# Two transformer blocks: mLSTM, windowed attention, sparse mixer, feed-forward layers

A Trainium2 kernel in Tile, and a series of changes to it. Each change is traced through the code, then its result is given.

The kernel runs 256 tokens, as two tiles of 128, through two blocks of mixers, feed-forward layers and gated embeddings. Python code records each engine call in `Sched`, with each `glue` body as one PE operation, and `run` then picks an order by list scheduling over dependencies, priorities and slot counts per tag. For `mb` and `ma`, weights and activations are split into a high and a low part, and each product is three matmuls accumulated in a `ps` tile, which is one PSUM bank of 512 fp32 columns with 8 slots. Tiles rotate through tagged slots such as `h2` (14), `nat` (9) and `wh` (8). The semaphores are generated by the framework from the tiles that the emitted instructions access.

## The inputs

The reference program's inputs, by name, type and shape:

~~~text
x: float32 [1, 256, 1024]
p: float32 [2, 1, 256, 256]
positions: int32 [1, 256]
a_w_in: float32 [1, 1024, 3080]
a_b_igate: float32 [1, 4]
a_b_fgate: float32 [1, 4]
a_head_norm_g: float32 [1, 1024]
a_w_out: float32 [1, 1024, 1024]
kv_w: float32 [1024, 512]
kv_b: float32 [512]
b_w_q: float32 [1, 1024, 1024]
b_b_q: float32 [1, 1024]
b_sinks: float32 [1, 16]
b_w_o: float32 [1, 1024, 1024]
b_b_o: float32 [1, 1024]
mix_ln_g: float32 [2, 1024]
mix_ln_b: float32 [2, 1024]
mlp_w_up: float32 [2, 1024, 4096]
mlp_w_down: float32 [2, 4096, 1024]
mlp_ln_g: float32 [2, 1024]
mlp_ln_b: float32 [2, 1024]
ple_w_gate: float32 [2, 1024, 1024]
ple_b_gate: float32 [2, 1024]
ple_w_proj: float32 [2, 256, 1024]
p_2: float32 [1, 1, 256, 256]
ffn1_norm_2: float32 [1, 1024]
ffn1_wg_2: float32 [1, 1024, 2816]
ffn1_wu_2: float32 [1, 1024, 2816]
ffn1_wd_2: float32 [1, 2816, 1024]
mix_norm_2: float32 [1, 1024]
w_in_2: float32 [1, 1024, 2848]
b_forget_2: float32 [1, 8]
q_norm_nsa_2: float32 [1, 64]
k_norm_cmp_2: float32 [1, 64]
k_norm_slc_2: float32 [1, 64]
k_norm_win_2: float32 [1, 64]
cmp_pos_k_2: float32 [1, 32, 64]
cmp_pos_v_2: float32 [1, 32, 64]
cmp_k_w1_2: float32 [1, 2048, 256]
cmp_k_w2_2: float32 [1, 256, 64]
cmp_v_w1_2: float32 [1, 2048, 256]
cmp_v_w2_2: float32 [1, 256, 64]
q_norm_fox_2: float32 [1, 64]
k_norm_fox_2: float32 [1, 64]
out_norm_nsa_2: float32 [1, 512]
out_norm_fox_2: float32 [1, 512]
w_out_2: float32 [1, 1024, 1024]
ffn2_norm_2: float32 [1, 1024]
ffn2_wg_2: float32 [1, 1024, 2816]
ffn2_wu_2: float32 [1, 1024, 2816]
ffn2_wd_2: float32 [1, 2816, 1024]
ple_gate_norm_2: float32 [1, 1024]
ple_w_gate_2: float32 [1, 1024, 1024]
ple_w_proj_2: float32 [1, 256, 1024]
ple_norm_2: float32 [1, 1024]
~~~

## The kernel

This version passes the check below. Parts that the changes do not touch are left out, as marked.

~~~python
import heapq
import math
from contextlib import ExitStack, contextmanager
from itertools import chain
import numpy as np
import concourse.bass as bass
import concourse.tile as tile
from concourse import mybir
from concourse._compat import with_exitstack
F32 = mybir.dt.float32
F32R = mybir.dt.float32r
BF16 = mybir.dt.bfloat16
I32 = mybir.dt.int32
AF = mybir.ActivationFunctionType
ALU = mybir.AluOpType
AX = mybir.AxisListType
PSUM = bass.MemoryType.PSUM
SBUF = bass.MemoryType.SB
P = 128
D = 1024
S = 256
NT = 2
NKD = D // P
NEG = -1e30
LN_EPS = 1e-5
RMS_EPS = 1e-6
ALPHA = (2 * 2) ** 0.25
DK = 128
TAIL = 3
C_ID, C_PRV, C_CAU, C_MT = 0, 128, 256, 384
C_INV = 512
C_CS2 = 528
C_CMN = 592
C_CM1 = 624
C_REP = 656
C_BLK = 784
C_SEL = 792
C_PAIR = 794
C_GRP = 798
C_W = 800
def _tables():
# ... lines 42 to 49 left out
    t[:, C_INV:C_INV + 16] = np.tile(inv1, 2)[None, :]
    inv2 = np.power(np.float32(500000.0), -np.arange(0, 16, 2, dtype=np.float32) / np.float32(16)).astype(np.float32)
    for k in range(NT):
        pos = (k * P + r).astype(np.float32)
        ang = pos[:, None] * inv2[None, :]
        t[:, C_CS2 + 16 * k:C_CS2 + 16 * k + 16] = np.tile(np.cos(ang), 2)
        t[:, C_CS2 + 32 + 16 * k:C_CS2 + 48 + 16 * k] = np.tile(np.sin(ang), 2)
# ... lines 57 to 59 left out
    gn, hn = np.arange(32), np.arange(P)
    t[:32, C_REP:C_REP + P] = (gn[:, None] % 16 == hn[None, :] % 16) & (gn[:, None] // 16 == hn[None, :] // 64)
    t[:, C_BLK:C_BLK + 8] = (r[:, None] // 16) == np.arange(8)[None, :]
    row = (r % 64)[:, None]
# ... lines 64 to 67 left out
class _Engine:
    def __init__(self, sched, key, eng):
        self._s, self._key, self._eng = sched, key, eng
    def __getattr__(self, method):
        return lambda *a, **k: self._s.record(self._key, self._eng, method, a, k)
class _Op:
    __slots__ = ("eng", "call", "cost", "seq", "prio", "need", "users", "ready", "tiles", "table", "end", "dma", "alts", "cols")
ACT_SETS = {"Exp": "exp", "Tanh": "exp", "Sigmoid": "sig", "Silu": "silu", "Ln": "ln", "Sin": "trig"}
class Sched:
    LAT = 200.0
    DMA_LAT = 2000.0
    DMA_RATE = 345.0
    GRAIN = 64
    WINDOW = 900
    STEAL = 1500.0
    TICK = 10240 / 3
    SWITCH = 1500.0
    def __init__(self, tc):
        self.tc, nc = tc, tc.nc
        self.ops, self.off = [], 0.0
        self.tensor = _Engine(self, "PE", nc.tensor)
        self.vector = _Engine(self, "DVE", nc.vector)
        self.scalar = _Engine(self, "ACT", nc.scalar)
        self.gpsimd = _Engine(self, "POOL", nc.gpsimd)
        self.sync = _Engine(self, "SP", nc.sync)
        self.tag_of, self.bufs, self.reserve = {}, {}, {}
        self.order = {}
# ... lines 95 to 97 left out
    def tile(self, pool, shape, dtype, tag, name, bufs, reserve=None):
        t = pool.tile(shape, dtype, tag=tag, name=name, bufs=bufs)
        ap = t[tuple(slice(None) for _ in shape)]
        self.tag_of[ap.name] = tag
        self.bufs[tag], self.reserve[tag] = bufs, reserve
        return ap
    @contextmanager
    def glue(self, cost=None):
        self.held = []
        yield
        calls, self.held = self.held, None
        self.add("PE", calls, cost)
    def parts(self, ap):
# ... lines 111 to 119 left out
        return self.masks[key]
    def record(self, eng, obj, method, args, kw):
        if self.held is not None and eng == "PE":
            self.held.append((obj, method, args, kw))
            return None
        return self.add(eng, [(obj, method, args, kw)])
    def add(self, eng, calls, cost=None):
        op = _Op()
        op.eng, op.call, op.seq = eng, calls, len(self.ops)
# ... lines 129 to 166 left out
        return op
    def also(self, call, key, method, *args, **kw):
        obj = {"DVE": self.vector, "POOL": self.gpsimd, "ACT": self.scalar}[key]._eng
        alt = _Op()
        alt.eng, alt.dma, alt.table, alt.cols = key, None, None, 0.0
        c = (obj, method, args, kw)
        call.alts[key] = ([c], self.cost(alt, c))
    def cost(self, op, call):
# ... lines 175 to 188 left out
        if op.eng == "SP":
            op.dma = float(np.prod(out.shape)) * 4.0
            return 450.0
        n = size(out)
        src = [a for a in list(args) + list(kw.values()) if isinstance(a, bass.AP) and a is not out]
        psum = any(a.space == PSUM for a in src)
        if op.eng == "ACT":
            if method == "activation":
                op.table = ACT_SETS.get(args[2].name)
            extra = sum(isinstance(kw.get(k), bass.AP) for k in ("bias", "scale", "accum_out"))
            return n / 1.2 + (51 if psum else 93) + 93 * extra
        if op.eng == "POOL":
            return 230 + 165.0 * n if kw.get("op") == ALU.pow else 100 + (1.8 if method == "tensor_tensor" else 0.9) * n
        if method in ("tensor_reduce", "bn_stats"):
            return size(src[0]) / 0.96 + 68
        if method == "tensor_tensor_scan":
            return 2 * n / 0.96 + 68
        if method in ("tensor_copy", "tensor_scalar", "tensor_scalar_mul", "tensor_scalar_add") and not psum:
            return n * 0.52 + 65
        return n / 0.96 + 68
    def due_times(self):
        ops, at = self.ops, 0.0
        for o in ops:
            o.prio = at
            if o.eng == "PE":
                at += o.cost
            o.prio = at if o.eng != "PE" else at - o.cost
        after = {}
        touch = {}
        for o in ops:
            for t in o.tiles:
                if t in self.tag_of:
                    touch.setdefault(t, []).append(o.seq)
        for tag, seq in self.order.items():
            n = self.bufs[tag]
            for i in range(len(seq) - n):
                f = touch[seq[i + n]][0]
                for s in touch[seq[i]]:
                    if s < f:
                        after.setdefault(s, []).append(f)
        for o in reversed(ops):
            if o.eng != "PE" and o.users:
                o.prio = max(ops[u].prio for u in o.users)
            lat = self.LAT if o.dma is None else self.DMA_LAT + o.dma / self.DMA_RATE
            for u in o.users + after.get(o.seq, []):
                v = ops[u]
                o.prio = min(o.prio, v.prio - o.cost - (0.0 if v.eng == o.eng else lat))
    def run(self):
        ops = self.ops
        self.due_times()
        left = {}
        for o in ops:
            for t in o.tiles:
                if t in self.tag_of:
                    left[t] = left.get(t, 0) + 1
        free = {tag: [0.0] * n for tag, n in self.bufs.items()}
# ... lines 245 to 252 left out
        for tag, seq in self.order.items():
# ... lines 254 to 258 left out
            if max(need[tag]) > self.bufs[tag]:
                raise RuntimeError(f"{tag}: {max(need[tag])} slots of {self.bufs[tag]} at {seq[need[tag].index(max(need[tag]))]}")
        def fits(tag, ts):
            ms = [at_of[t] for t in ts]
            if len(free[tag]) < len(ms):
                return False
            later = ahead[tag] + ms
            return all(need[tag][i] + sum(h > i for h in later) <= self.bufs[tag] for i in range(nxt[tag], max(ms)))
        engs = ("PE", "ACT", "DVE", "POOL", "SP")
        at = {e: 0.0 for e in engs}
        avail = {e: [] for e in engs}
        future = {e: [] for e in engs}
        blocked = {}
        dma_at, table, order = 0.0, None, []
        tick = [self.TICK, 2.0, 0.0]
        parked, done, front = [], [False] * len(ops), 0
        def push(o):
            if o.seq > front + self.WINDOW:
                heapq.heappush(parked, (o.seq, o.seq))
            else:
                heapq.heappush(future[o.eng], (o.ready, o.prio, o.seq))
        for o in ops:
            if o.need == 0:
                push(o)
        todo = len(ops)
        while todo:
            best = None
            for e in engs:
                if avail[e]:
                    s = at[e]
                elif future[e]:
                    s = max(at[e], future[e][0][0])
                else:
                    continue
# ... lines 293 to 298 left out
            for x in ("POOL", "DVE", "ACT"):
                if at[x] > now or avail[x] or future[x] and future[x][0][0] <= now:
                    continue
                for src in ("DVE", "ACT"):
                    if src == x:
                        continue
                    wait = max(0.0, at[src] - now)
                    for p, s in sorted(avail[src]):
                        o = ops[s]
                        wait += o.cost
                        if x in o.alts and o.alts[x][1] + self.STEAL < wait and not any(t in self.tag_of and t not in held for t in o.tiles if t != o.call[0][2][0].name):
                            thief = (x, src, p, s)
                            break
# ... lines 312 to 375 left out
            end = now + cost
            at[e] = end
            if o.dma is not None:
                dma_at = max(dma_at, now + 100.0) + o.dma / self.DMA_RATE
                end = dma_at + self.DMA_LAT
            o.end = end
            order.append((now, s))
            todo -= 1
            done[s] = True
            while front < len(ops) and done[front]:
                front += 1
            while parked and parked[0][0] <= front + self.WINDOW:
                v = ops[heapq.heappop(parked)[1]]
                v.ready = max(v.ready, now)
                heapq.heappush(future[v.eng], (v.ready, v.prio, v.seq))
            for u in o.users:
                v = ops[u]
                v.ready = max(v.ready, end if v.eng == e and o.dma is None else end + self.LAT)
                v.need -= 1
                if v.need == 0:
                    push(v)
            for t in o.tiles:
                if t in left:
                    left[t] -= 1
                    if left[t] == 0:
                        tag = self.tag_of[t]
                        free[tag].append(end + self.LAT)
                        ahead[tag].remove(at_of[t])
                        for _, b in blocked.pop(tag, []):
                            ops[b].ready = max(ops[b].ready, now)
                            push(ops[b])
        self.makespan = max(o.end for o in ops); print("predicted", self.makespan)
        self.order_list = order
        with self.tc.manual_schedule():
# ... lines 410 to 412 left out
class XT:
    def __init__(self, hi, lo):
        self.hi, self.lo = hi, lo
    def st(self, k, t):
        c = slice(t * P, (t + 1) * P)
        return self.hi[:, k, c], self.lo[:, k, c]
    def mv(self, k):
        return self.hi[:, k, :], self.lo[:, k, :]
self_end = object()
class Block:
    def __init__(self, ctx, tc, A, out, dbg):
        self.nc, self.A, self.out, self.dbg = Sched(tc), A, out, dbg or {}
        self.n = 0
        pool = lambda name, **kw: ctx.enter_context(tc.tile_pool(name=name, bufs=1, **kw))
        self.cp, self.wp, self.xp, self.sp = pool("cp"), pool("wp"), pool("xp"), pool("sp")
        self.pp = pool("pp", space=PSUM)
    def nm(self, s):
        self.n += 1
        return f"{s}_{self.n}"
    def const(self, w, name, dtype=F32, p=P):
        return self.cp.tile([p, w], dtype, name=name)[:, :]
    def _t(self, pool, w, tag, dtype, bufs, reserve, p=P):
        return self.nc.tile(pool, [p, w], dtype, tag, self.nm(tag), bufs, reserve)
    def nat(self, dtype=F32, w=1024):
        return self._t(self.xp, 1024, "nat", dtype, 9, 2)[:, :w]
    def hT(self, dtype=F32, w=512):
        return self.h2(dtype, w)
    def h2(self, dtype=F32, w=512):
        return self._t(self.xp, 512, "h2", dtype, 14, 3)[:, :w]
    def ps(self):
        return self._t(self.pp, 512, "ps", F32, 8, 2)
    def sm(self, tag, w, dtype=F32, bufs=2, p=P):
        return self._t(self.sp, w, tag, dtype, bufs, None, p)
    def new_xT(self):
        hi = self._t(self.xp, NKD * S, "xh", F32R, 2, None)
        lo = self._t(self.xp, NKD * S, "xl", F32R, 2, None)
        r = lambda a: a.rearrange("p (k t) -> p k t", k=NKD)
        return XT(r(hi), r(lo))
    def bcast(self, src, w):
        t = self._t(self.xp, 1024, "bc", F32, 2, None)[:, :w]
        self.nc.sync.dma_start(t, src.partition_broadcast(P))
        return t
    def dump(self, key, t, ap):
        if key in self.dbg:
            self.nc.sync.dma_start(self.dbg[key][t * P:(t + 1) * P, :], ap)
    def wsplit(self, src, hi, lo):
        nc = self.nc
        nc.also(nc.scalar.copy(hi, src), "DVE", "tensor_copy", hi, src)
        b = hi.bitcast(F32)
        nc.also(nc.vector.tensor_sub(lo, src, b), "POOL", "tensor_tensor", lo, src, b, op=ALU.subtract)
    def wload(self, src, na, nb, gain=None):
        nc = self.nc
        per = max(1, 1024 // nb)
        state = []
        def load():
            raw = self._t(self.wp, 2048, "wr", F32, 3, None)
            raw = raw[:, :na * nb].rearrange("p (a b) -> p a b", a=na)
            o = 0
            for v in src if isinstance(src, list) else [src]:
                n = v.shape[2]
                nc.sync.dma_start(raw[:, :, o:o + n], v)
                o += n
            state.extend([raw, {}])
        def get(a):
            if not state:
                load()
            raw, parts = state
            a0 = a // per * per
            if a0 not in parts:
                m = min(per, na - a0)
                hi = self._t(self.wp, 1024, "wh", F32R, 8, None)
                lo = self._t(self.wp, 1024, "wl", F32R, 8, None)
                hi = hi[:, :m * nb].rearrange("p (a b) -> p a b", a=m)
                lo = lo[:, :m * nb].rearrange("p (a b) -> p a b", a=m)
                if gain is None:
                    self.wsplit(raw[:, a0:a0 + m, :], hi, lo)
                for x in range(m if gain is not None else 0):
                    g = gain[:, a0 + x:a0 + x + 1]
                    nc.scalar.activation(hi[:, x, :], raw[:, a0 + x, :], AF.Identity, scale=g)
                    nc.vector.scalar_tensor_tensor(lo[:, x, :], raw[:, a0 + x, :], g, hi[:, x, :].bitcast(F32), op0=ALU.mult, op1=ALU.subtract)
                parts[a0] = (hi, lo)
            hi, lo = parts[a0]
            return hi[:, a - a0, :], lo[:, a - a0, :]
        return get
    def wcols(self, W, c0, n, nk=NKD, per=None, gain=None):
        v = W.rearrange("(k p) n -> p k n", p=P)
        per = per or min(nk, 2048 // n)
        fs = [self.wload(v[:, k0:k0 + min(per, nk - k0), c0:c0 + n], min(per, nk - k0), n, None if gain is None else gain[:, k0:k0 + per])
              for k0 in range(0, nk, per)]
        return lambda k: fs[k // per](k % per)
    def mb(self, out, x, w, first, last):
        (xh, xl), (wh, wl) = x, w
        mm = self.nc.tensor.matmul
        with self.nc.glue():
            mm(out, xh, wh, start=first, stop=False)
            mm(out, xh, wl, start=False, stop=False)
            mm(out, xl, wh, start=False, stop=last)
    def ma(self, out, w, x, first, last):
        (xh, xl), (wh, wl) = x, w
        mm = self.nc.tensor.matmul
        with self.nc.glue():
            mm(out, wh, xh, start=first, stop=False)
            mm(out, wh, xl, start=False, stop=False)
            mm(out, wl, xh, start=False, stop=last)
    def gemm_b(self, out, X, t, wf, ks, first=True, last=True, kx=0):
        ks = list(ks)
        for k in ks:
            self.mb(out, X.st(k + kx, t), wf(k), first and k == ks[0], last and k == ks[-1])
    @staticmethod
    def go(*gens):
        for g in gens:
            for _ in g:
                pass
    @staticmethod
    def weave(*pairs):
        live = [[iter(g), n] for g, n in pairs]
        while live:
            for p in list(live):
                for _ in range(p[1]):
                    if next(p[0], self_end) is self_end:
                        live.remove(p)
                        break
    def lin(self, X, t, wf, n, evac):
        ps = self.ps()[:, :n]
        for k in range(NKD):
            self.mb(ps, X.st(k, t), wf(k), k == 0, k == NKD - 1)
            yield
        evac(ps)
    def split(self, src, hi, lo):
        self.nc.scalar.copy(hi, src)
        self.nc.vector.tensor_sub(lo, src, hi.bitcast(F32))
    def to_T(self, src, X, t, k0, nblk):
        c = slice(t * P, (t + 1) * P)
        for b in range(0, nblk, 4):
            m = min(4, nblk - b)
            ps = self.ps()[:, :m * P].rearrange("p (b t) -> p b t", b=m)
            with self.nc.glue():
                for j in range(m):
                    self.nc.tensor.transpose(ps[:, j, :], src[:, (b + j) * P:(b + j + 1) * P], self.ident)
            self.split(ps, X.hi[:, k0 + b:k0 + b + m, c], X.lo[:, k0 + b:k0 + b + m, c])
    def consts(self):
        nc, A = self.nc, self.A
        self.tab = self.const(C_W, "tab")
        nc.sync.dma_start(self.tab[:, :P], A["c_tab"][:, :P])
        self.ident = self.tab[:, :P]
    def consts2(self):
        nc, A = self.nc, self.A
        nc.sync.dma_start(self.tab[:, P:], A["c_tab"][:, P:])
        bf = self.const(4 * P, "bf", BF16)
        nc.vector.tensor_copy(bf, self.tab[:, :4 * P])
        self.id16, self.band16, self.cau16, self.mt16 = bf[:, :P], bf[:, P:3 * P], bf[:, 2 * P:3 * P], bf[:, 3 * P:]
        self.nhalf = self.const(8, "nhalf")
        nc.gpsimd.memset(self.nhalf, -0.5)
        self.ones = self.const(P, "ones")
        nc.gpsimd.memset(self.ones, 1.0)
    def rsqrt(self, dst, src, w):
        self.nc.gpsimd.tensor_tensor(dst, src, self.nhalf[:, :w], op=ALU.pow)
    def logsig(self, x, dst, w):
        nc = self.nc
        a, e, u, c = (self.sm("lg" + s, 16, bufs=1)[:, :w] for s in "aeuc")
# ... lines 573 to 575 left out
        nc.scalar.activation(a, u, AF.Ln)
        nc.vector.scalar_tensor_tensor(c, u, -1.0, e, op0=ALU.add, op1=ALU.subtract)
        nc.vector.tensor_sub(a, a, c)
        nc.vector.tensor_scalar(u, x, -1.0, 0.0, op0=ALU.mult, op1=ALU.max)
        nc.vector.scalar_tensor_tensor(dst, u, -1.0, a, op0=ALU.mult, op1=ALU.subtract)
    def layer_norm(self, y, g, b, dst):
        nc = self.nc
        st = self.sm("lnst", 12)[:, :].rearrange("p (a b) -> p a b", a=2)
        mv, rs = self.sm("lnmv", 2), self.sm("lnrs", 1)
        for h in range(2):
            nc.vector.bn_stats(st[:, h, :], y[:, h * 512:(h + 1) * 512])
        nc.vector.bn_aggr(mv, st)
        nc.vector.tensor_scalar_add(rs, mv[:, 1:2], LN_EPS)
        self.rsqrt(rs, rs, 1)
        nc.vector.scalar_tensor_tensor(y, y, mv[:, 0:1], g, op0=ALU.subtract, op1=ALU.mult)
        nc.vector.scalar_tensor_tensor(dst, y, rs, b, op0=ALU.mult, op1=ALU.add)
    def rms_norm(self, x, g, dst, w=D):
        nc = self.nc
        ss, rs = self.sm("rmss", 1), self.sm("rmrs", 1)
        nc.scalar.activation(dst, x, AF.Square, accum_out=ss)
        nc.vector.tensor_scalar(rs, ss, 1.0 / w, RMS_EPS, op0=ALU.mult, op1=ALU.add)
        self.rsqrt(rs, rs, 1)
        nc.vector.scalar_tensor_tensor(dst, x, rs, g, op0=ALU.mult, op1=ALU.mult)
    def proj_ple(self, l, W, res):
        nc = self.nc
        pn, hi, lo = self.h2(), self.h2(F32R), self.h2(F32R)
        nc.sync.dma_start(pn, self.A["pT"][:, l, :])
        self.split(pn, hi, lo)
        X = XT(*(a.rearrange("p (k t) -> p k t", k=2) for a in (hi, lo)))
        wf = [self.wcols(W, g * 512, 512, nk=2) for g in range(2)]
        res += [self.nat(), self.nat()]
        for t in range(NT):
            for g in range(2):
                ps = self.ps()
                self.gemm_b(ps, X, t, wf[g], range(2))
                nc.scalar.copy(res[t][:, g * 512:(g + 1) * 512], ps)
                yield
    def ffn(self, X, ups, dn, F, finish):
        nc = self.nc
# ... lines 615 to 618 left out
        def newpair(i):
            hi, lo = self.hT(F32R), self.hT(F32R)
            hTs[i] = XT(*(a[:, :].rearrange("p (k t) -> p k t", k=2) for a in (hi, lo)))
            return hTs[i]
        def act(pss):
            r, h = self.h2(), self.h2()
            if gated:
                nc.scalar.activation(r, pss[0], AF.Silu)
                nc.vector.tensor_mul(h, pss[1], r)
            else:
                nc.scalar.activation(r, pss[0], AF.Relu)
                nc.vector.scalar_tensor_tensor(h, pss[0], 0.0, r, op0=ALU.max, op1=ALU.mult)
            return h
# ... lines 632 to 634 left out
            def run(t):
                pss = [self.ps() for _ in ups]
                for ps, wf in zip(pss, wfs):
                    self.gemm_b(ps, X, t, wf, range(NKD))
                h = act(pss)
                for j in range(2):
                    self.to_T(h[:, j * 256:(j + 1) * 256], prs[j], t, 0, 2)
# ... lines 642 to 664 left out
        def down(i, t, h, k):
            pr = hTs[i]
            w = tuple(a[:, h * 512:(h + 1) * 512] for a in wds[i](k))
            self.mb(accs[t][h], pr.st(k, t), w, i == 0 and k == 0, i == npair - 1 and k == 1)
# ... lines 669 to 683 left out
        for t in range(NT):
# ... lines 685 to 688 left out
            finish(t, accs[t])
    def lin_tiles(self, X, W, groups, evac):
        for i0 in range(0, len(groups), 2):
            gs = groups[i0:i0 + 2]
            wfs = [self.wcols(W, c0, n) for c0, n in gs]
            for t in range(NT):
                for j, (c0, n) in enumerate(gs):
                    yield from self.lin(X, t, wfs[j], n, lambda ps: evac(t, i0 + j, ps))
    def load_xT(self):
        nc = self.nc
        X = self.new_xT()
        for h in range(2):
            raw = self._t(self.wp, 2048, "wr", F32, 3, None)[:, :1024]
            nc.sync.dma_start(raw, self.A["xT"][:, h * 1024:(h + 1) * 1024])
            r = raw.rearrange("p (k t) -> p k t", k=4)
            self.wsplit(r, X.hi[:, 4 * h:4 * h + 4, :], X.lo[:, 4 * h:4 * h + 4, :])
        return X
    def load_x(self):
        xs = []
        for t in range(NT):
            x = self.nat()
            self.nc.sync.dma_start(x, self.A["x"][0, t * P:(t + 1) * P, :])
            xs.append(x)
        return xs
    def mlstm(self, X, xs, W, b_ig, b_fg, head_g, w_out, finish):
        nc = self.nc
        qk = []
        def qk_proj(i):
            wf = self.wcols(W, i * 256, 256, per=2 if i == 0 else None)
            ps = self.ps()
            for fb in range(2):
                for k in range(NKD):
                    self.ma(ps[:, fb * S:(fb + 1) * S], tuple(a[:, fb * P:(fb + 1) * P] for a in wf(k)), X.mv(k), k == 0, k == NKD - 1)
            q = self.hT()
            nc.scalar.copy(q, ps)
            qk.append(q)
        qk_proj(0)
        self.consts2()
        wg = self.wload(W[:, 3072:3080].rearrange("(k p) n -> p k n", p=P), NKD, 8)
        gb = self.sm("gb", 8, bufs=1)
        nc.sync.dma_start(gb[:, 0:4], b_ig.partition_broadcast(P))
        nc.sync.dma_start(gb[:, 4:8], b_fg.partition_broadcast(P))
        psg = self.ps()
        for k in range(NKD):
            self.ma(psg[:8, :S], wg(k), X.mv(k), k == 0, k == NKD - 1)
        rg = self.h2()[:8, :S]
        nc.scalar.copy(rg, psg[:8, :S])
        psg = self.ps()
        for t in range(NT):
            nc.tensor.transpose(psg[:, t * 8:(t + 1) * 8], rg[:, t * P:(t + 1) * P], self.ident[:8, :8])
        G = self.sm("mlg", 16, bufs=1)
# ... lines 740 to 743 left out
        LF = self.sm("mllf", 16, bufs=1)
# ... lines 745 to 749 left out
        R = self.h2()[:4, :]
# ... lines 751 to 793 left out
        def all_scores():
            for h in range(4):
                score(h)
                yield
# ... lines 798 to 802 left out
        def ogate(t, i, ps):
            c = slice(i * 512, (i + 1) * 512)
            og = self.h2()
            nc.scalar.activation(og, ps, AF.Sigmoid)
            nc.vector.tensor_mul(og, og, hg[:, c])
            nc.vector.tensor_mul(hz[t][:, c], hz[t][:, c], og)
# ... lines 809 to 811 left out
        Y = self.new_xT()
# ... lines 813 to 816 left out
    def mlstm_read(self, Ps, vs, cols, hz):
# ... lines 818 to 829 left out
        for t in range(NT):
# ... lines 831 to 858 left out
            yield
    def out_proj(self, Y, t, wfs, finish):
        pss = [self.ps() for _ in range(2)]
        for k0 in (0, 4):
            for g in range(2):
                for k in range(k0, k0 + 4):
                    self.mb(pss[g], Y.st(k, t), wfs[g](k), k == 0, k == NKD - 1)
                    yield
        finish(t, pss)
    def halves(self, W):
        return [self.wcols(W, g * 512, 512) for g in range(2)]
    def rope(self, x, cos, sin, H):
        nc = self.nc
        x16 = x[:, :, 0:16]
        a = self.sm("rpa", 128)[:, :16 * H].rearrange("p (h c) -> p h c", h=H)
        c, s = (v[:, None, :].to_broadcast([P, H, 16]) for v in (cos, sin))
        nc.vector.tensor_mul(a, x16, s)
        nc.vector.tensor_mul(x16, x16, c)
        nc.vector.tensor_sub(x16[:, :, 0:8], x16[:, :, 0:8], a[:, :, 8:16])
        nc.vector.tensor_add(x16[:, :, 8:16], x16[:, :, 8:16], a[:, :, 0:8])
    def rope_tables(self):
# ... lines 880 to 905 left out
        return [(cos[:, t * 16:t * 16 + 16], sin[:, t * 16:t * 16 + 16]) for t in range(NT)]
    def attend(self, t, q, k, pv, band=False, row=None, sink=None, gate=None):
        nc = self.nc
        w = P if t == 0 else S
# ... lines 910 to 963 left out
    def swa(self, X, xs, finish, proj):
        nc, A = self.nc, self.A
        H = 16
# ... lines 967 to 974 left out
        Y = self.new_xT()
        def do_kv(t, ps):
            nc.vector.tensor_add(kvn[t], ps, kvb)
            self.rope(kvn[t][:, :256].rearrange("p (h d) -> p h d", d=64), *tabs[t], 4)
            pt = self.ps()[:, :S].rearrange("p (g s) -> p g s", g=2)
            for g in range(2):
                nc.tensor.transpose(pt[:, g, :], kvn[t][:, g * P:(g + 1) * P], self.ident)
            nc.scalar.copy(kT[:, :, t * P:(t + 1) * P], pt)
# ... lines 983 to 994 left out
        def att(g, t):
            op = self.ps()[:, :].rearrange("p (i s) -> p i s", i=4)
            def pv(il, b, eT):
                for j in range(2):
                    nc.tensor.matmul(op[64 * j:64 * j + 64, il[0]:il[-1] + 1, :], kvn[b][:, 256 + (2 * g + j) * 64:320 + (2 * g + j) * 64], eT[j],
                                     start=b == 0, stop=b == t, skip_group_check=True)
# ... lines 1001 to 1003 left out
            self.split(op, Y.hi[:, 4 * g:4 * g + 4, c], Y.lo[:, 4 * g:4 * g + 4, c])
        def both(W, c0, evac):
            w = self.wcols(W, c0, 512)
            for t in range(NT):
                yield from self.lin(X, t, w, 512, lambda ps: evac(t, ps))
# ... lines 1009 to 1019 left out
    def residual_ln(self, xs, g_ap, b_ap, alpha):
        blk, nc = self, self.nc
        class Fin:
            X = None
            out = None
            def __call__(f, t, pss):
                if f.X is None:
                    f.X, f.out = blk.new_xT(), []
                    f.g, f.b = blk.bcast(g_ap, D), blk.bcast(b_ap, D)
                y = blk.nat()
                for h in range(2):
                    c = slice(h * 512, (h + 1) * 512)
                    nc.vector.scalar_tensor_tensor(y[:, c], xs[t][:, c], alpha, pss[h], op0=ALU.mult, op1=ALU.add)
                x = blk.nat()
                blk.layer_norm(y, f.g, f.b, x)
                f.out.append(x)
                blk.to_T(x, f.X, t, 0, NKD)
        return Fin()
    def ple1(self, xs, X, l, proj):
        nc, A = self.nc, self.A
        bg = self.bcast(A["ple_b_gate"][l, :], D)
        outs, Y = [self.nat(), self.nat()], self.new_xT()
        def evac(t, i, ps):
            c = slice(i * 512, (i + 1) * 512)
            z = self.h2()
            nc.vector.tensor_add(z, ps, bg[:, c])
            nc.scalar.activation(z, z, AF.Sigmoid)
            nc.vector.tensor_mul(z, z, proj[t][:, c])
            nc.vector.tensor_add(outs[t][:, c], z, xs[t][:, c])
            self.to_T(outs[t][:, c], Y, t, 4 * i, 4)
        self.go(self.lin_tiles(X, A["ple_w_gate"][l], [(0, 512), (512, 512)], evac))
        return outs, Y
    def block1(self):
        A = self.A
        self.consts()
        X = self.load_xT()
        xs = None
        for l in range(2):
            proj = []
            gen = self.proj_ple(l, A["ple_w_proj"][l], proj)
            if l == 0:
                xs = []
                f1 = self.residual_ln(xs, A["mix_ln_g"][l, :], A["mix_ln_b"][l, :], ALPHA)
                self.mlstm(X, xs, A["a_w_in"][0], A["a_b_igate"][0, :], A["a_b_fgate"][0, :], A["a_head_norm_g"][0, :], A["a_w_out"][0], f1)
                self.go(gen)
            else:
                f1 = self.residual_ln(xs, A["mix_ln_g"][l, :], A["mix_ln_b"][l, :], 1.0)
                self.swa(X, xs, f1, gen)
            for t in range(NT):
                self.dump(f"ln1_{l}", t, f1.out[t])
            f2 = self.residual_ln(f1.out, A["mlp_ln_g"][l, :], A["mlp_ln_b"][l, :], ALPHA)
            self.ffn(f1.X, [A["mlp_w_up"][l]], A["mlp_w_down"][l], 4096, f2)
            for t in range(NT):
                self.dump(f"ln2_{l}", t, f2.out[t])
            xs, X = self.ple1(f2.out, f2.X, l, proj)
            for t in range(NT):
                self.dump(f"x_{l}", t, xs[t])
        return xs, X
    def norm_T(self, hs, g, X, t):
        a = self.nat()
        self.rms_norm(hs[t], g, a)
        self.to_T(a, X, t, 0, NKD)
    def block2(self, xs):
        nc, A = self.nc, self.A
        g = self.bcast(A["ffn1_norm_2"][0, :], D)
        X = self.new_xT()
        for t in range(NT):
            self.norm_T(xs, g, X, t)
        class Fin:
            def __init__(f, hs, scale, gain):
                f.hs, f.scale, f.gain, f.out, f.X = hs, scale, gain, [], None
            def __call__(f, t, pss):
                h = self.nat()
# ... lines 1093 to 1101 left out
                self.norm_T(f.out, f.g, f.X, t)
        f1 = Fin(xs, 0.5, A["mix_norm_2"])
        self.ffn(X, [A["ffn1_wg_2"][0], A["ffn1_wu_2"][0]], A["ffn1_wd_2"][0], 2816, f1)
        for t in range(NT):
            self.dump("h1", t, f1.out[t])
        f2 = Fin(f1.out, 1.0, A["ffn2_norm_2"])
        e = []
        self.mixer(f1.X, f2, self.proj_ple(2, A["ple_w_proj_2"][0], e))
        for t in range(NT):
            self.dump("h2", t, f2.out[t])
        gp = self.bcast(A["ple_norm_2"][0, :], D)
        for t in range(NT):
            self.rms_inplace(e[t], gp)
        f3 = Fin(f2.out, 0.5, A["ple_gate_norm_2"])
        self.ffn(f2.X, [A["ffn2_wg_2"][0], A["ffn2_wu_2"][0]], A["ffn2_wd_2"][0], 2816, f3)
        for t in range(NT):
            self.dump("h3", t, f3.out[t])
        def evac(t, i, ps):
            c = slice(i * 512, (i + 1) * 512)
            z = self.h2()
            nc.scalar.activation(z, ps, AF.Sigmoid)
            nc.vector.tensor_mul(z, z, e[t][:, c])
            nc.vector.tensor_add(z, z, f3.out[t][:, c])
            nc.sync.dma_start(self.out[0, t * P:(t + 1) * P, c], z)
        self.go(self.lin_tiles(f3.X, A["ple_w_gate_2"][0], [(0, 512), (512, 512)], evac))
    def rms_inplace(self, x, g):
        a = self.nat()
        self.rms_norm(x, g, a)
        self.nc.vector.tensor_copy(x, a)
    def head_norm(self, src, H, dst, pairs=False):
        nc = self.nc
        sq = self.h2()[:, :64 * H].rearrange("p (h d) -> p h d", d=64)
        ss = self.sm("hnss", 8)[:, :H]
        nc.scalar.activation(sq, src, AF.Square)
        nc.vector.tensor_reduce(ss, sq, axis=AX.X, op=ALU.add)
        nc.vector.tensor_scalar(ss, ss, 1.0 / 64, RMS_EPS, op0=ALU.mult, op1=ALU.add)
        self.rsqrt(ss, ss, H)
        if pairs:
            nc.vector.tensor_mul(dst.rearrange("p (i j) d -> p j i d", j=2), src.rearrange("p (j i) d -> p j i d", j=2),
                                 ss.rearrange("p (j i) -> p j i", j=2)[:, :, :, None].to_broadcast([P, 2, 4, 64]))
        else:
            nc.vector.tensor_mul(dst, src, ss[:, :, None].to_broadcast([P, H, 64]))
    def mixer(self, X, finish, proj):
        nc, A = self.nc, self.A
        W = A["w_in_2"][0]
# ... lines 1147 to 1170 left out
        Y = self.new_xT()
        def to_heads(q, dsts, t, g):
            pt = self.ps()[:, :].rearrange("p (i s) -> p i s", i=4)
            with nc.glue():
                for i in range(4):
                    nc.tensor.transpose(pt[:, i, :], q[:, i * P:(i + 1) * P], self.ident)
            for j in range(2):
                nc.scalar.activation(dsts[j][:, :, t * P:(t + 1) * P], pt[:, 2 * j:2 * j + 2, :], AF.Identity, scale=gcol[:, g:g + 1])
        def to_keys(k, b, t, g):
            pt = self.ps()[:, :P]
            nc.tensor.transpose(pt, k, self.ident)
            nc.scalar.activation(kT[:, b, t * P:(t + 1) * P], pt, AF.Identity, scale=gcol[:, g:g + 1])
# ... lines 1183 to 1232 left out
        def nsa(t, br):
            gt = self.sm("sgt", 8)
            nc.vector.tensor_copy(gt, gates[t][:, :, br + 1])
            def pv(il, b, eT):
                for j in range(2):
                    nc.tensor.matmul(banks[t][64 * j:64 * j + 64, il[0]:il[-1] + 1, :], u[b][:, 384 + 256 * br + 64 * j:448 + 256 * br + 64 * j], eT[j],
                                     start=br == 1 and il[0] == 0 and b == 0, stop=False, skip_group_check=True)
            yield from self.attend(t, tok(t), lambda i, j: kT[64 * j:64 * j + 64, br, :], pv, gate=gt)
# ... lines 1241 to 1286 left out
        def evac_fox(t, dsts, g, ps):
            q = self.h2()
            self.head_norm(hd(ps), 8, hd(q))
            to_heads(q, dsts, t, g)
# ... lines 1291 to 1293 left out
            def row(ps, il, j, w):
                nc.tensor.matmul(ps, sel[:72, j:j + 1].to_broadcast([72, P]), R[:, il[0]:il[-1] + 1, 0:w], start=False, stop=False, skip_group_check=True)
            def pv(il, b, eT):
                for m, i in enumerate(il):
                    for j in range(2):
                        h = 2 * i + j
                        nc.tensor.matmul(op[64 * j:64 * j + 64, i, :], vf[:, b * 512 + h * 64:b * 512 + h * 64 + 64], eT[j][:, m, :],
                                         start=b == 0 and i == 0, stop=b == t, skip_group_check=True)
# ... lines 1302 to 1304 left out
        def out(t, ws):
# ... lines 1306 to 1313 left out
            finish(t, pss)
        def both(c0, evac):
            w = self.wcols(W, c0, 512)
            for t in range(NT):
                yield from self.lin(X, t, w, 512, lambda ps: evac(t, ps))
        def small():
            v = W.rearrange("(k p) n -> p k n", p=P)
            w = [self.wload([v[:, k0:k0 + 4, 1024:1304], v[:, k0:k0 + 4, 2840:2848]], 4, 288) for k0 in (0, 4)]
            for t in range(NT):
                yield from self.lin(X, t, lambda k: w[k // 4](k % 4), 288, lambda ps: evac3(t, ps))
        self.go(both(0, lambda t, ps: evac1(t, 0, ps)), small())
        self.weave((both(512, lambda t, ps: evac1(t, 1, ps)), 2), (chain(nsa(0, 1), nsa(1, 1)), 1))
        R = forget_rows()
# ... lines 1327 to 1336 left out
    def compress(self, u, gcm, res):
# ... lines 1338 to 1340 left out
        for kind, (_, _, pn) in enumerate(kinds):
# ... lines 1342 to 1360 left out
            bs.append(blk.rearrange("p j g n -> p j (g n)"))
            yield
        hid = self.ps()[:, :256]
        views = [A[k[0]][0].rearrange("(k p) n -> p k n", p=P) for k in kinds]
        for j0 in range(0, 16, 8):
            w1 = []
            for v in views:
                w = self._t(self.wp, 2048, "wr", F32, 3, None).rearrange("p (j n) -> p j n", j=8)
                nc.sync.dma_start(w, v[:, j0:j0 + 8, :])
                w1.append(w)
            for j in range(8):
                with nc.glue(256 * 4 / 2.4 + 50):
                    for kind in range(2):
                        nc.tensor.matmul(hid[64 * kind:64 * kind + 32, :], bs[kind][:, j0 + j, :], w1[kind][:, j, :],
                                         start=j0 + j == 0, stop=j0 + j == 15, skip_group_check=True)
                yield
        hn, ex = self.h2()[:, :256], self.h2()[:, :256]
        for kind in range(2):
            r = slice(64 * kind, 64 * kind + 32)
            nc.scalar.activation(ex[r, :], hid[r, :], AF.Exp, scale=-1.0)
            nc.vector.tensor_scalar_add(ex[r, :], ex[r, :], 1.0)
            nc.vector.reciprocal(ex[r, :], ex[r, :])
            nc.vector.tensor_mul(hn[r, :], hid[r, :], ex[r, :])
            pth = self.ps()[:, :64]
            with nc.glue():
                for f in range(2):
                    nc.tensor.transpose(pth[:, f * 32:(f + 1) * 32], hn[r, f * P:(f + 1) * P], self.ident[r, r])
            hT = self.sm("chid", 64)
            nc.vector.tensor_copy(hT, pth)
            hT = hT.rearrange("p (f c) -> p f c", f=2)
            w2 = self.sm("cx", P, bufs=3)[:, :].rearrange("p (f d) -> p f d", f=2)
            nc.sync.dma_start(w2, A[kinds[kind][1]][0].rearrange("(f p) d -> p f d", p=P))
            ps = self.ps()[:32, :64]
            with nc.glue():
                for f in range(2):
                    nc.tensor.matmul(ps, hT[:, f, :], w2[:, f, :], start=f == 0, stop=f == 1)
            if kind == 0:
                sq, ss = self.sm("cx", P, bufs=3)[:32, :64], self.sm("cmss", 1)[:32, :]
                nc.scalar.activation(sq, ps, AF.Square, accum_out=ss)
                nc.vector.tensor_scalar(ss, ss, 1.0 / 64, RMS_EPS, op0=ALU.mult, op1=ALU.add)
                nc.gpsimd.tensor_tensor(ss, ss, self.nhalf[:32, 0:1], op=ALU.pow)
                sg = self.sm("cmsg", 2)[:32, :]
                nc.vector.tensor_scalar(sg, self.tab[:32, C_GRP:C_GRP + 2], ss, None, op0=ALU.mult)
                kn = self.sm("cx", P, bufs=3)[:32, :].rearrange("p (a d) -> p a d", a=2)
                for a in range(2):
# ... lines 1406 to 1421 left out
def kernel_body(ctx: ExitStack, tc: tile.TileContext, A, out, dbg=None):
    b = Block(ctx, tc, A, out, dbg)
    xs, _ = b.block1()
    b.block2(xs)
    b.nc.run()
_INS = [
# ... lines 1428 to 1435 left out
def _layouts(inputs):
# ... lines 1437 to 1442 left out
    cols = [np.tile(np.concatenate([one, inputs[n][0, 16:]]), 2) for n in ("q_norm_nsa_2", "k_norm_slc_2", "k_norm_win_2")]
    cols += [np.tile(inputs[n][0], 2) for n in ("q_norm_fox_2", "k_norm_fox_2")]
# ... lines 1445 to 1455 left out
def kernel(**inputs):
# ... lines 1457 to 1461 left out
    for name, a in [(n, np.ascontiguousarray(inputs[n])) for n in _INS] + list(_layouts(inputs).items()):
        arrays[f"in_{name}_dram"] = a
        A[name] = nc.dram_tensor(f"in_{name}_dram", a.shape, mybir.dt.from_np(a.dtype), kind="ExternalInput").ap()
    out = nc.dram_tensor("out_0_dram", (1, S, D), F32, kind="ExternalOutput").ap()
# ... lines 1466 to 1470 left out
~~~

## The check

Each version is built for the chip and then run in the instruction-level simulator with its race detector on. The run must end, and the outputs must be finite and agree with the reference within bounds. A version can fail by a data race (a PSUM bank conflict among them), a semaphore race, a deadlock, NaN or inf, wrong values, a read of memory that it has not written, or a refusal by the build. The simulator fills memory that was never written with NaN and refuses most reads of bytes that still belong to an earlier tile. Tile gives a tile its slot at its first write; tiles of one tag take their slots in the order in which the code first writes them, while other ready work may be reordered; a deadlock over slots is found when the kernel is built.

## Change 1, to the kernel above

~~~diff
--- before.py
+++ after.py
@@ -1374,20 +1374,23 @@
                         nc.tensor.matmul(hid[64 * kind:64 * kind + 32, :], bs[kind][:, j0 + j, :], w1[kind][:, j, :],
                                          start=j0 + j == 0, stop=j0 + j == 15, skip_group_check=True)
                 yield
-        hn, ex = self.h2()[:, :256], self.h2()[:, :256]
-        for kind in range(2):
+        hn = self.h2()[:, :256]
+        ex, hT2 = self.sm("cex", P, bufs=1), self.sm("chid", P, bufs=1)
+        pths = [self.ps()[:, :64] for _ in range(2)]
+        for kind, pth in enumerate(pths):
             r = slice(64 * kind, 64 * kind + 32)
-            nc.scalar.activation(ex[r, :], hid[r, :], AF.Exp, scale=-1.0)
-            nc.vector.tensor_scalar_add(ex[r, :], ex[r, :], 1.0)
-            nc.vector.reciprocal(ex[r, :], ex[r, :])
-            nc.vector.tensor_mul(hn[r, :], hid[r, :], ex[r, :])
-            pth = self.ps()[:, :64]
+            nc.scalar.copy(hn[r, :], hid[r, :])
             with nc.glue():
                 for f in range(2):
                     nc.tensor.transpose(pth[:, f * 32:(f + 1) * 32], hn[r, f * P:(f + 1) * P], self.ident[r, r])
-            hT = self.sm("chid", 64)
-            nc.vector.tensor_copy(hT, pth)
-            hT = hT.rearrange("p (f c) -> p f c", f=2)
+            nc.scalar.activation(ex[:, 64 * kind:64 * kind + 64], pth, AF.Exp, scale=-1.0)
+        nc.vector.tensor_scalar_add(ex, ex, 1.0)
+        nc.vector.reciprocal(ex, ex)
+        for kind, pth in enumerate(pths):
+            nc.vector.tensor_mul(hT2[:, 64 * kind:64 * kind + 64], pth, ex[:, 64 * kind:64 * kind + 64])
+        yield
+        for kind in range(2):
+            hT = hT2[:, kind * 64:kind * 64 + 64].rearrange("p (f c) -> p f c", f=2)
             w2 = self.sm("cx", P, bufs=3)[:, :].rearrange("p (f d) -> p f d", f=2)
             nc.sync.dma_start(w2, A[kinds[kind][1]][0].rearrange("(f p) d -> p f d", p=P))
             ps = self.ps()[:32, :64]
~~~

In `compress`, the raw `hid` rows are copied to `hn` and transposed into two `ps` tiles, and the exponential, reciprocal and product then run on the transposed values into `hT2`, with an added `yield`. Two things are to be checked: whether `hid` and both `pths` fit in the `ps` slots beside the woven work, and whether every element of `ex` and `hT2` is written before it is read.

`hid` is last read by `nc.scalar.copy(hn[r, :], hid[r, :])` for `kind` 1, and the transposes into `pths[1]` read the `hn` rows that this copy writes. A slot is given at the first write, so in code order the function holds `hid` with `pths[0]`, then `pths[0]` with `pths[1]`: two of the 8 `ps` slots, no more than the old code, which held `hid` with `pth`. Both `pths` have their last read in the `tensor_mul` before the added `yield`, so in code order work woven in there meets neither. Each `ps` tile is 512 fp32 columns, one bank, so the transposes from partitions 0 and 64 write different banks, as the Trainium skill's PSUM page demands of different row tiles that nothing orders.

Each transpose turns 32 rows by 128 columns into 128 partitions by 32 columns, so `f` 0 and 1 fill all 64 columns of `pth`. The two Exp calls fill `ex` columns 0 to 63 and 64 to 127 before `tensor_scalar_add(ex, ex, 1.0)` reads them. The two products fill the same halves of `hT2`, and each `hT` slices one written half. Of `hn`, only the copied rows 0 to 31 and 64 to 95 are read.

Verdict: it passes the check.

Result: the version passed the check.

## Change 2, to the kernel above

~~~diff
--- before.py
+++ after.py
@@ -697,11 +697,10 @@
     def load_xT(self):
         nc = self.nc
         X = self.new_xT()
-        for h in range(2):
-            raw = self._t(self.wp, 2048, "wr", F32, 3, None)[:, :1024]
-            nc.sync.dma_start(raw, self.A["xT"][:, h * 1024:(h + 1) * 1024])
-            r = raw.rearrange("p (k t) -> p k t", k=4)
-            self.wsplit(r, X.hi[:, 4 * h:4 * h + 4, :], X.lo[:, 4 * h:4 * h + 4, :])
+        for k in range(0, NKD, 2):
+            raw = self.h2()
+            nc.sync.dma_start(raw, self.A["xT"][:, k * S:(k + 2) * S])
+            self.wsplit(raw.rearrange("p (k t) -> p k t", k=2), X.hi[:, k:k + 2, :], X.lo[:, k:k + 2, :])
         return X
     def load_x(self):
         xs = []
~~~

`load_xT` now loads the input in four pieces of two k-blocks through `h2` tiles, instead of two pieces of four through `wr` tiles. Two things are to be checked: whether the four `raw` tiles get and release `h2` slots in an order that lets every later `h2` tile be placed, and whether the pieces fill all of `X.hi` and `X.lo` with matching columns of `xT`.

`block1` calls `self.consts()` and then `self.load_xT()`, and neither takes another `h2` tile, so the four `raw` tiles are the first four of that tag and use 4 of its 14 slots. Each is written by one DMA and read by the two operations of `wsplit`, the copy into `hi` and the subtraction into `lo`. Those need only `raw` and the first tiles of `xh` and `xl`, which have 2 slots each. None of them waits for a later `h2` tile. `run` returns a slot when `left[t] == 0`, that is after both reads, so all four slots come back whatever later code does.

`k` takes 0, 2, 4 and 6. Each DMA reads `xT` columns `k * S` to `(k + 2) * S`, 512 columns, which is the full width of `raw`. The rearrange with `k=2` gives two blocks of 256, and they go to `X.hi[:, k:k + 2, :]` and `X.lo[:, k:k + 2, :]`. Four pieces of 512 make 2048, which is `NKD * S`, so every block is filled from its own columns. The subtraction reads the `hi` slice that the copy writes, so it follows that copy.

Verdict: it passes the check.

Result: the version passed the check.

## Change 3, on top of change 1

This one passes the check and is taken as given; later changes start from it.

~~~diff
--- before.py
+++ after.py
@@ -75,6 +75,7 @@
 ACT_SETS = {"Exp": "exp", "Tanh": "exp", "Sigmoid": "sig", "Silu": "silu", "Ln": "ln", "Sin": "trig"}
 class Sched:
     LAT = 200.0
+    SELF = 125.0
     DMA_LAT = 2000.0
     DMA_RATE = 345.0
     GRAIN = 64
@@ -203,8 +204,10 @@
             return size(src[0]) / 0.96 + 68
         if method == "tensor_tensor_scan":
             return 2 * n / 0.96 + 68
+        if method == "reciprocal":
+            return n * 6.7 + 65
         if method in ("tensor_copy", "tensor_scalar", "tensor_scalar_mul", "tensor_scalar_add") and not psum:
-            return n * 0.52 + 65
+            return n * 0.52 + 65 * len(src)
         return n / 0.96 + 68
     def due_times(self):
         ops, at = self.ops, 0.0
@@ -390,7 +393,8 @@
                 heapq.heappush(future[v.eng], (v.ready, v.prio, v.seq))
             for u in o.users:
                 v = ops[u]
-                v.ready = max(v.ready, end if v.eng == e and o.dma is None else end + self.LAT)
+                lag = self.LAT if v.eng != e or o.dma is not None else 0.0 if e == "PE" else self.SELF
+                v.ready = max(v.ready, end + lag)
                 v.need -= 1
                 if v.need == 0:
                     push(v)
~~~

## Change 4, on top of change 3

~~~diff
--- before.py
+++ after.py
@@ -235,7 +235,7 @@
             lat = self.LAT if o.dma is None else self.DMA_LAT + o.dma / self.DMA_RATE
             for u in o.users + after.get(o.seq, []):
                 v = ops[u]
-                o.prio = min(o.prio, v.prio - o.cost - (0.0 if v.eng == o.eng else lat))
+                o.prio = min(o.prio, v.prio - o.cost - (lat if v.eng != o.eng else 0.0 if o.eng == "PE" else self.SELF))
     def run(self):
         ops = self.ops
         self.due_times()
@@ -1379,19 +1379,18 @@
                                          start=j0 + j == 0, stop=j0 + j == 15, skip_group_check=True)
                 yield
         hn = self.h2()[:, :256]
-        ex, hT2 = self.sm("cex", P, bufs=1), self.sm("chid", P, bufs=1)
-        pths = [self.ps()[:, :64] for _ in range(2)]
-        for kind, pth in enumerate(pths):
+        pth = self.ps()[:, :P]
+        for kind in range(2):
             r = slice(64 * kind, 64 * kind + 32)
             nc.scalar.copy(hn[r, :], hid[r, :])
             with nc.glue():
                 for f in range(2):
-                    nc.tensor.transpose(pth[:, f * 32:(f + 1) * 32], hn[r, f * P:(f + 1) * P], self.ident[r, r])
-            nc.scalar.activation(ex[:, 64 * kind:64 * kind + 64], pth, AF.Exp, scale=-1.0)
+                    nc.tensor.transpose(pth[:, kind * 64 + f * 32:kind * 64 + (f + 1) * 32], hn[r, f * P:(f + 1) * P], self.ident[r, r])
+        ex, hT2 = self.sm("cex", P, bufs=1), self.sm("chid", P, bufs=1)
+        nc.scalar.activation(ex, pth, AF.Exp, scale=-1.0)
         nc.vector.tensor_scalar_add(ex, ex, 1.0)
         nc.vector.reciprocal(ex, ex)
-        for kind, pth in enumerate(pths):
-            nc.vector.tensor_mul(hT2[:, 64 * kind:64 * kind + 64], pth, ex[:, 64 * kind:64 * kind + 64])
+        nc.vector.tensor_mul(hT2, pth, ex)
         yield
         for kind in range(2):
             hT = hT2[:, kind * 64:kind * 64 + 64].rearrange("p (f c) -> p f c", f=2)
~~~

`due_times` now counts `SELF` between dependent operations on one engine other than PE, and `compress` transposes both kinds into one `pth` tile, evaluated by single full-width operations. Two things are to be checked: whether transposes from partitions 0 and 64 can share the bank of `pth` with each other's columns intact, and whether the order under the new priorities satisfies every tag's slots.

`hn[r, ...]` starts at partition 0 for `kind` 0 and at partition 64 for `kind` 1, 32 rows each. By the Trainium skill's TensorE page the start partition selects the row tile, so the two kinds use different row tiles of the array. `pth` is now one `ps` tile, one bank: `kind` 0 fills columns 0 to 63 and `kind` 1 columns 64 to 127, both on all 128 partitions. The PSUM page forbids different row tiles to write one bank and quadrant at the same time, and leaves the ordering to software. Disjoint columns do not lift that.

The transposes of `kind` 1 wait for the second `nc.scalar.copy(hn[r, :], hid[r, :])`, which reads only `hid`. Nothing in that chain waits for the transposes of `kind` 0, `glue` joins only one kind, and Exp comes after both. PE order is no wait, since row tiles run concurrently. The write to columns 64 to 95 can meet the write to columns 32 to 63.

The new `SELF` term shifts `prio` alone; slots are still gated by counts. The unordered pair in `pth` is a race.

Verdict: it fails with a data race.

Result: the version failed with a data race.

~~~text
PsumBankConflict: PSUM bank conflict (core 0): PE WRITE(ps_1514_1593) and the earlier PE WRITE(ps_1514_1593) both use PSUM bank 3, partitions 0-31, and nothing orders them: the earlier instruction is PE instruction #5199 and engine PE is only synchronized with PE instructions through #5197. PSUM collision: two Tensor Engine matmuls from different row tiles (stationary operands at SBUF partitions 0 and 64, tiling mode 32x128) write the same PSUM bank quadrant (partitions 0-127 and 0-127) without ordering. The PE array runs different row tiles of one tiling mode concurrently; on trn2 this is NRT error 1004 (PSUM_COLLISION) at 4 or more fp32 columns per matmul and silently wrong sums at 1-2 columns. Order the two with a semaphore wait, or put them on different banks. (neuron-cc's scheduler fences such pairs, in a pass concourse does not run; Tile serializes the accesses to each PSUM bank.)
[cut]
~~~
